# A change to a kernel

A Trainium2 kernel in Tile. Each change is traced through the code before it is run; then its result is given, and at the end why.

## The inputs

From the reference program:

~~~python
D_MODEL = 2048
BATCH = 1
SEQ = 256
DEPTH = 1
A_HEADS = 16
A_HEAD_DIM = 64
A_KV_GROUPS = 4
A_REP = A_HEADS // A_KV_GROUPS
A_WIDTH = A_HEADS * A_HEAD_DIM
A_KV_WIDTH = A_KV_GROUPS * A_HEAD_DIM
CMP_BLOCK = 32
CMP_STRIDE = 16
CMP_HIDDEN = 4 * A_HEAD_DIM
SEL_BLOCK = 64
SEL_TOPK = 16
SEL_QCHUNK = 32
WIN_SIZE = 512
FORCE_BONUS = 1.0e4
B_HEADS = 8
B_HEAD_DIM = 128
B_WIDTH = B_HEADS * B_HEAD_DIM
DILATION_PATTERNS = ((128, 1), (512, 4), (2048, 16))
BAND_BLOCK = 128
ROPE_THETA = 500000.0
ROPE_FRACTION = 4
EPS = 1e-6
NEG = -1e30
IN_SIZES = (A_WIDTH,) + (A_KV_WIDTH,) * 6 + (A_HEADS * 3, A_WIDTH) + (B_WIDTH,) * 4 + (D_MODEL, D_MODEL)
N_IN = sum(IN_SIZES)
IN_SPLITS = [int(s) for s in np.cumsum(IN_SIZES)[:-1]]
F32 = jnp.float32
CHUNK = 64
Q_BLOCK = 128
SSM_WIDTH = 1024
SSM_GROUP = 16
SSM_GROUPS = SSM_WIDTH // SSM_GROUP
SSM_STATE = 64
ATTN_WIDTH = 1024
N_HEADS = 8
HEAD_DIM = ATTN_WIDTH // N_HEADS // 2
V_DIM = 2 * HEAD_DIM
N_BUCKETS = 32
def setup_inputs(seed=0):
    out = dict(first_inputs(seed))
    for name, value in second_inputs(seed + 1).items():
        if name != "x":
            out[name + "_2"] = value
    return out
def setup_inputs(seed=0):
    import zlib
    import numpy as np
    out = dict(_drawn_inputs(seed))
    spreads = {}
    factors = {'b_ada': 3.169,
     'g_pre': 3.841,
     'g_post': 4.865,
     'pe_ck': 8.0,
     'pe_cv': 27.7,
     'norm1_w_2': 14.364,
     'lam_re_2': 64.0,
     'lam_im_2': 43.176,
     'log_step_2': 45.416,
     'ssm_b_re_2': 58.216,
     'ssm_b_im_2': 59.792,
     'ssm_c_re_2': 59.568,
     'ssm_c_im_2': 59.992,
     'b_glu_2': 35.889,
     'q_norm_w_2': 8.0,
     'k_norm_w_2': 8.0,
     'lambda_q1_2': 61.837,
     'lambda_k1_2': 26.921,
     'subln_w_2': 21.984,
     'norm2_w_2': 4.529,
     'lambda_q2_2': 8.0,
     'lambda_k2_2': 8.0}
    for name, (base, spread) in spreads.items():
        noise = np.random.default_rng([zlib.crc32(name.encode()), seed]).standard_normal(out[name].shape)
        drawn = base * np.exp(spread * noise) if base else spread * noise
        out[name] = __import__('jax').numpy.asarray(drawn.astype(out[name].dtype))
    for name, factor in factors.items():
        out[name] = (out[name] * factor).astype(out[name].dtype)
    return out
~~~

## The kernel

This version passes the check below. Parts that the changes do not touch are left out, as marked.

~~~python
import math
from contextlib import ExitStack
import numpy as np
import concourse.bass as bass
import concourse.tile as tile
from concourse import mybir
from concourse._compat import with_exitstack
F = mybir.dt.float32
R = mybir.dt.float32r
BF = mybir.dt.bfloat16
I32 = mybir.dt.int32
AF = mybir.ActivationFunctionType
ALU = mybir.AluOpType
AX = mybir.AxisListType
P = 128
S = 256
D = 2048
NEG = -1e30
TWO_PI = 2.0 * math.pi
MAGIC = 12582912.0
GELU_C = math.sqrt(2.0 / math.pi)
SUB, ADD, MUL, MAX = ALU.subtract, ALU.add, ALU.mult, ALU.max
def _pi_parts():
    parts, rest = [], np.longdouble("6.283185307179586476925286766559005768")
    for bits in (8, 9, 10):
        e = math.floor(math.log2(float(rest)))
        q = np.longdouble(2.0) ** (e - bits + 1)
        c = np.floor(rest / q) * q
        parts.append(float(c))
        rest = rest - c
    parts.append(float(np.float32(rest)))
    return parts
PI_PARTS = _pi_parts()
class K:
    def __init__(self, ctx, tc, a, out, dbg=None):
        self.tc, self.nc, self.a, self.out, self.dbg = tc, tc.nc, a, out, dbg
        self.lanes = [], []
        ec = ctx.enter_context
        self.cst = ec(tc.tile_pool(name="cst", bufs=1))
        self.wp = ec(tc.tile_pool(name="wp", bufs=1))
        self.io = ec(tc.tile_pool(name="io", bufs=1))
        self.sm = ec(tc.tile_pool(name="sm", bufs=4))
        self.ps = ec(tc.tile_pool(name="ps", bufs=1, space=bass.MemoryType.PSUM))
        self.dr = ec(tc.tile_pool(name="dr", bufs=1, space=bass.MemoryType.DRAM))
    def step(self):
        for lane in self.lanes:
            if lane:
                lane[0][2] += lane[0][1]
            while lane and lane[0][2] > 0:
                try:
                    lane[0][2] -= next(lane[0][0])
                except StopIteration:
                    lane.pop(0)
    def drain(self, lane=None):
        for q in self.lanes if lane is None else self.lanes[lane:lane + 1]:
            while q:
                for _ in q.pop(0)[0]:
                    pass
    def later(self, gen, rate, lane=0):
        self.lanes[lane].append([gen, rate, 0.0])
    def d(self, name, ap):
        if self.dbg is not None and name in self.dbg:
            self.nc.sync.dma_start(self.dbg[name], ap)
    def acc(self):
        return self.ps.tile([P, 512], F, tag="acc", name="acc", bufs=4)
    def pS(self):
        return self.ps.tile([P, 512], F, tag="pS", name="pS", bufs=2)
    def pT(self):
        return self.ps.tile([P, 512], F, tag="pT", name="pT", bufs=2)
    def ev(self, shape=(P, 512), dtype=F):
        return self.io.tile(list(shape), dtype, tag="ev", name="ev", bufs=3)
    def bv(self, shape=(P, 512), dtype=F):
        return self.io.tile(list(shape), dtype, tag="bv", name="bv", bufs=3)
    def small(self, n, name="small", shape=None):
        return self.sm.tile(shape or [P, n], F, tag=f"sm{n}", name=name, bufs=6)
    def split(self, n=2):
        wh = self.wp.tile([P, 2, 512], R, tag="wh", name="wh", bufs=3)
        wl = self.wp.tile([P, 2, 512], R, tag="wl", name="wl", bufs=3)
        return wh, wl
    def w32(self):
        return self.wp.tile([P, 4, 512], F, tag="w32", name="w32", bufs=3)
    def mm3(self, acc, xh, xl, wh, wl, start, stop):
        mm = self.nc.tensor.matmul
        mm(acc, xh, wh, start=start, stop=False)
        mm(acc, xh, wl, start=False, stop=False)
        mm(acc, xl, wh, start=False, stop=stop)
    def wunit(self, w, g, u):
        nc = self.nc
        w32 = self.w32()
        nc.sync.dma_start(w32, w[g, u])
        for h in range(2):
            wh, wl = self.split()
            src = w32[:, 2 * h:2 * h + 2, :]
            nc.scalar.copy(wh, src)
            nc.vector.tensor_tensor(wl, src, wh.bitcast(F), op=SUB)
            for kk in range(2):
                yield 4 * u + 2 * h + kk, wh[:, kk, :], wl[:, kk, :]
            self.step()
    def gemm(self, x, w, g, evac, units=None, k0=0, bank=None):
        xh, xl = x
        units = units if units is not None else range(w.shape[1])
        bank = bank or self.acc
        accs = [bank(), bank()]
        last = 4 * units[-1] + 3
        first = 4 * units[0]
        for u in units:
            for k, wh, wl in self.wunit(w, g, u):
                for t in range(2):
                    c = slice(t * P, t * P + P)
                    self.mm3(accs[t], xh[:, k - k0, c], xl[:, k - k0, c], wh, wl, k == first, k == last)
        for t in range(2):
            evac(t, accs[t])
# ... lines 113 to 115 left out
        accs = [self.acc(), self.acc()]
# ... lines 117 to 128 left out
    def transpose(self, dst, src, rows=P):
        self.nc.tensor.transpose(dst, src, self.ident[:rows, :rows])
    def t4(self, src):
        p = self.pT()
        for i in range(4):
            self.transpose(p[:, i * P:i * P + P], src[:, i * P:i * P + P])
        return p
    def hilo(self, h, l, src, scale=1.0):
        nc = self.nc
        if scale == 1.0:
            nc.scalar.copy(h, src)
            nc.vector.tensor_tensor(l, src, h.bitcast(F), op=SUB)
        else:
            nc.scalar.activation(h, src, AF.Copy, scale=scale)
            nc.vector.scalar_tensor_tensor(l, src, scale, h.bitcast(F), op0=MUL, op1=SUB)
    def rsqrt(self, out, ss, n, eps):
        w = ss.shape[-1]
        m = self.small(w, "ms", list(ss.shape))
        self.nc.vector.tensor_scalar(m, ss, 1.0 / n, eps, op0=MUL, op1=ADD)
        self.nc.gpsimd.tensor_tensor(out, m, self.mhalf[:, :w], op=ALU.pow)
    def sincos(self, sin, cos, ang, shape):
        nc, sm = self.nc, self.sm
        k = sm.tile(shape, F, tag="sck", name="sck", bufs=1)
        r = sm.tile(shape, F, tag="scr", name="scr", bufs=1)
# ... lines 153 to 164 left out
    def rope(self, x, cc, ss, half):
        nc = self.nc
        sh = list(x.shape)
        n = sh[1]
        t = self.sm.tile([P, n, 2 * half], F, tag="ropet", name="ropet", bufs=2)
        u = self.sm.tile([P, n, 2 * half], F, tag="ropeu", name="ropeu", bufs=2)
        b = [P, n, 2 * half]
        h = [P, n, half]
        nc.vector.tensor_tensor(t, x[:, :, :2 * half], cc.to_broadcast(b), op=MUL)
        nc.vector.tensor_tensor(u[:, :, :half], x[:, :, half:2 * half], ss[:, :, :half].to_broadcast(h), op=MUL)
        nc.vector.tensor_tensor(u[:, :, half:], x[:, :, :half], ss[:, :, half:].to_broadcast(h), op=MUL)
        nc.vector.tensor_tensor(x[:, :, :2 * half], t, u, op=ADD)
    def rope_tables(self, ang, n, half, name):
        nc = self.nc
        sn = self.sm.tile([P, n, half], F, tag=name + "sn", name="sn", bufs=1)
        cc = self.cst.tile([P, n, 2 * half], F, name=name + "cc")
        ss = self.cst.tile([P, n, 2 * half], F, name=name + "ss")
        self.sincos(sn, cc[:, :, :half], ang, [P, n, half])
        nc.vector.tensor_copy(cc[:, :, half:], cc[:, :, :half])
        nc.vector.tensor_scalar(ss[:, :, :half], sn, -1.0, None, op0=MUL)
        nc.vector.tensor_copy(ss[:, :, half:], sn)
        return cc, ss
    def consts(self):
# ... lines 188 to 192 left out
        self.ident = c.tile([P, P], F, name="ident")
        ld(self.ident, a["c_ident"])
        self.ccol = c.tile([P, 16], F, name="ccol")
        ld(self.ccol, a["c_cols"])
        self.vec = c.tile([P, 6, 16], F, name="vec")
        ld(self.vec, a["vecs"])
        self.ones = c.tile([P, P], F, name="ones")
        nc.vector.memset(self.ones, 1.0)
        self.mhalf = c.tile([P, 16], F, name="mhalf")
        nc.vector.memset(self.mhalf, -0.5)
    def tables(self, m):
        nc, a, c = self.nc, self.a, self.cst
        ld = nc.scalar.dma_start
        posi = c.tile([P, 3], I32, name="posi")
        ld(posi, a["pos"])
        inv = c.tile([P, 24], F, name="inv")
        ld(inv, a["c_inv"])
        cm = c.tile([P, 2, 2, 32], F, name="cmask")
        ld(cm, a["c_cmp"])
        self.cmask = cm
        rm = c.tile([P, 10], F, name="rmask")
        ld(rm, a["c_rows"])
        self.rmask = rm
        self.pe = c.tile([P, 2, 16], F, name="pe")
        ld(self.pe, a["pe"])
        self.identb = c.tile([P, P], BF, name="identb")
# ... lines 219 to 221 left out
        self.cnt = m.tile([P, S], F, name="cnt")
        nc.scalar.dma_start(self.cnt, a["c_cnt"])
        self.maska = m.tile([P, 2, P], BF, name="maska")
        nc.vector.tensor_copy(self.maska[:, 0, :], mb[:, :P])
        nc.vector.tensor_copy(self.maska[:, 1, :], mb[:, :P])
        self.maskb = m.tile([P, S], BF, name="maskb")
        nc.vector.tensor_copy(self.maskb, mb[:, P:384])
        posf = c.tile([P, 3], F, name="posf")
        nc.vector.tensor_copy(posf, posi)
        anga = c.tile([P, 3, 8], F, name="anga")
        angb = c.tile([P, 2, 16], F, name="angb")
# ... lines 233 to 236 left out
        self.ra = self.rope_tables(anga, 3, 8, "ra")
        self.rb = self.rope_tables(angb, 2, 16, "rb")
    def first(self):
        with ExitStack() as ctx:
            self._first(ctx)
    def _first(self, ctx):
        tc, nc, a = self.tc, self.nc, self.a
        m = ctx.enter_context(tc.tile_pool(name="b1", bufs=1))
        H = self.io.tile([P, 16, S], R, tag="H", name="hH")
        L = self.io.tile([P, 16, S], R, tag="L", name="hL")
        x = (H, L)
        crow = m.tile([1, D], F, tag="S9", name="crow")
        nc.sync.dma_start(crow, a["c_row"])
        ab = m.tile([P, 2, 4, 512], F, tag="S23", name="ab")
        ab = [ab[:, 0], ab[:, 1], m.tile([P, 4, 512], F, tag="S6", name="ab2")]
        nc.sync.dma_start(ab[0], a["w_ada_ss"][0, 0])
        xT = m.tile([P, 16, S], F, tag="S8", name="xT")
        for i in range(4):
            nc.sync.dma_start(xT[:, 4 * i:4 * i + 4, :], a["xT"][:, 4 * i:4 * i + 4, :])
        cb = m.tile([P, 4, 512], F, tag="S0", name="cb")
        for q in range(4):
            pc = self.pT()
            nc.tensor.matmul(pc, self.ones[:1, :], crow[:, q * 512:q * 512 + 512], start=True, stop=True)
            nc.scalar.copy(cb[:, q, :], pc)
        sq = m.tile([P, 2, 4, S], F, tag="S1", name="sq")
        for i in range(4):
            nc.scalar.activation(sq[:, min(i, 1)], xT[:, 4 * i:4 * i + 4, :], AF.Square)
            if i:
                nc.vector.tensor_tensor(sq[:, 0], sq[:, 0], sq[:, 1], op=ADD)
        sq = sq[:, 0]
        for w in (2, 1):
            nc.vector.tensor_tensor(sq[:, :w, :], sq[:, :w, :], sq[:, w:2 * w, :], op=ADD)
        pr = self.pT()
        for t in range(2):
            nc.tensor.matmul(pr[:, t:t + 1], sq[:, 0, t * P:t * P + P], self.ones[:, :1], start=True, stop=True)
        r = self.small(2, "r0")
        self.rsqrt(r, pr[:, :2], D, 1e-6)
        prb = self.pT()
        for t in range(2):
            dg = self.ev([P, P])
            nc.vector.tensor_scalar(dg, self.ident, r[:, t:t + 1], None, op0=MUL)
            nc.tensor.matmul(prb[:, t * P:t * P + P], self.ones, dg, start=True, stop=True)
        rb = m.tile([P, S], F, name="rbc")
        nc.scalar.copy(rb, prb[:, :S])
        b1 = self.cst.tile([P, 16], F, name="b1")
        nc.vector.tensor_scalar(b1, self.vec[:, 1, :], 1.0, None, op0=ADD)
        accs = [self.acc() for _ in range(4)] + [self.pS() for _ in range(2)]
        gs = m.tile([P, 16, 2], F, name="gs")
        parts = {}
        for tag, pool, gg in (("S1", m, (0, 1)), ("X", self.io, (2, 3)), ("S9", m, (4, 5))):
            pt = pool.tile([P, 2, 2, 512], F, tag=tag, name="part" + tag)
            for i, g in enumerate(gg):
                parts[g] = pt[:, i]
        def piece(g, units, add):
            pend = [self.pT(), self.pT()]
            lo, hi = 4 * units[0], 4 * units[-1] + 3
            for u in units:
                for k, wh, wl in self.wunit(a["w_in"], g, u):
                    for t in range(2):
                        c = slice(t * P, t * P + P)
                        self.mm3(pend[t], H[:, k, c], L[:, k, c], wh, wl, k == lo, k == hi)
            for t in range(2):
                if add:
                    nc.vector.tensor_tensor(parts[g][:, t, :], pend[t], parts[g][:, t, :], op=ADD)
                else:
                    nc.scalar.copy(parts[g][:, t, :], pend[t])
        pieces = {3: [(0, [0], 0)], 4: [(1, [0], 0)], 5: [(2, [0], 0)], 7: [(0, [1], 1), (1, [1], 1)],
                  8: [(2, [1], 1), (3, [0, 1], 0)], 9: [(4, [0, 1], 0)], 10: [(5, [0, 1], 0)],
                  11: [(0, [2], 1), (1, [2], 1)], 12: [(2, [2], 1), (3, [2], 1)], 13: [(4, [2], 1), (5, [2], 1)]}
        for j in range(16):
            for s in range(2):
                w = ab[(2 * j + s) % 3]
                if j or s:
                    nc.sync.dma_start(w, a["w_ada_ss"][j, s])
                pa = self.small(2, "pa")
                for q in range(2):
                    e = m.tile([P, 2, 512], F, tag="junk", name="junk")
                    nc.vector.scalar_tensor_tensor(e, w[:, 2 * q:2 * q + 2, :], 1.0, cb[:, 2 * q:2 * q + 2, :],
                                                   op0=MUL, op1=MUL, accum_out=pa[:, q:q + 1])
                if s == 0:
                    nc.vector.scalar_tensor_tensor(gs[:, j, 1:2], pa[:, 0:1], pa[:, 1:2], self.vec[:, 0, j:j + 1],
                                                   op0=ADD, op1=ADD)
                else:
                    nc.vector.scalar_tensor_tensor(gs[:, j, 0:1], pa[:, 0:1], pa[:, 1:2], b1[:, j:j + 1],
                                                   op0=ADD, op1=ADD)
                    nc.vector.tensor_tensor(gs[:, j, 0:1], gs[:, j, 0:1], self.vec[:, 2, j:j + 1], op=MUL)
            w = self.w32()
            nc.sync.dma_start(w[:, :3, :], a["w_in0"][j])
            halves = []
            for lo, n in ((0, 2), (2, 1)):
                wh, wl = self.split()
                nc.scalar.copy(wh[:, :n, :], w[:, lo:lo + n, :])
                nc.vector.tensor_tensor(wl[:, :n, :], w[:, lo:lo + n, :], wh[:, :n, :].bitcast(F), op=SUB)
                halves += [(wh[:, i, :], wl[:, i, :]) for i in range(n)]
            if j % 4 == 0:
                nc.vector.tensor_tensor(xT[:, j:j + 4, :], xT[:, j:j + 4, :],
                                        rb.unsqueeze(1).to_broadcast([P, 4, S]), op=MUL)
            xr = self.ev([P, S])
            nc.scalar.activation(xr, xT[:, j, :], AF.Identity, scale=gs[:, j, 0:1], bias=gs[:, j, 1:2])
            self.hilo(H[:, j, :], L[:, j, :], xr)
            for g in range(3):
                for t in range(2):
                    c = slice(t * P, t * P + P)
                    self.mm3(accs[2 * g + t], H[:, j, c], L[:, j, c], *halves[g], j == 0, j == 15)
            for p in pieces.get(j, ()):
                piece(*p)
        def second_half(g, evac):
            def ev(t, acc):
                nc.vector.tensor_tensor(parts[g][:, t, :], acc, parts[g][:, t, :], op=ADD)
                evac(t, parts[g][:, t, :])
            self.gemm(x, a["w_in"], g, ev, units=[3])
        self.tables(m)
        kc2 = m.tile([P, 2, 4, S], F, tag="S0", name="kc2")
        qk = m.tile([P, 2, 8, S], F, tag="S23", name="qk")
        qaT = qk[:, 0]
        kT = qk[:, 1].rearrange("p (g b) s -> p g b s", b=2)
        vA = m.tile([P, 2, 2, S], F, name="vA")
# ... lines 354 to 372 left out
        win = a["w_in"]
        def roped_T(dst, g, nh, tab, half):
            def evac(t, acc):
                e = self.ev()
                nc.scalar.copy(e, acc)
                self.rope(e.rearrange("p (h d) -> p h d", h=nh), tab[0][:, t:t + 1, :], tab[1][:, t:t + 1, :], half)
                p4 = self.t4(e)
                nc.vector.tensor_copy(dst[:, 4 * g:4 * g + 4, t * P:t * P + P], p4.rearrange("p (g q) -> p g q", g=4))
            return evac
        def ga_gates():
            wga = self.w32()
            nc.sync.dma_start(wga.rearrange("p a b -> p (a b)")[:, :768], a["w_ga"])
            wh, wl = self.split()
            src = wga.rearrange("p a b -> p (a b)")[:, :768]
            whv = wh.rearrange("p a b -> p (a b)")[:, :768]
            wlv = wl.rearrange("p a b -> p (a b)")[:, :768]
            nc.scalar.copy(whv, src)
            nc.vector.tensor_tensor(wlv, src, whv.bitcast(F), op=SUB)
            pg = self.pT()
            for k in range(16):
                c = slice(48 * k, 48 * k + 48)
                o = pg[:48, :S]
                nc.tensor.matmul(o, whv[:, c], H[:, k, :], start=k == 0, stop=False)
                nc.tensor.matmul(o, wlv[:, c], H[:, k, :], start=False, stop=False)
                nc.tensor.matmul(o, whv[:, c], L[:, k, :], start=False, stop=k == 15)
            gaT = m.tile([48, S], F, name="gaT")
            nc.scalar.copy(gaT, pg[:48, :S])
            pg2 = self.pT()
            for t in range(2):
                self.transpose(pg2[:, t * 64:t * 64 + 48], gaT[:, t * P:t * P + P], 48)
            gate = m.tile([P, 2, 48], F, name="gate")
            nc.scalar.activation(gate, pg2[:, :128].rearrange("p (t n) -> p t n", t=2)[:, :, :48], AF.Tanh, scale=0.5)
            nc.vector.tensor_scalar(gate, gate, 0.5, 0.5, op0=MUL, op1=ADD)
            return gate
        gacc = None
        def gate_row(gacc):
            for k in range(16):
# ... lines 410 to 412 left out
                for q in range(4):
                    c = slice(q * 512, q * 512 + 512)
                    if k == 0:
                        nc.vector.tensor_scalar(gacc[:, c], wv[:, c], self.ccol[:, k:k + 1], None, op0=MUL)
                    else:
                        nc.vector.scalar_tensor_tensor(gacc[:, c], wv[:, c], self.ccol[:, k:k + 1], gacc[:, c],
                                                       op0=MUL, op1=ADD)
                    yield 0.6
            for n in range(4):
                c = slice(n * 512, n * 512 + 512)
                pg = self.pT()
                nc.tensor.matmul(pg, self.ones, gacc[:, c], start=True, stop=True)
                bg = self.bv()
                nc.sync.dma_start(bg, a["b_gate"][:, c].to_broadcast([P, 512]))
                gp = self.bv()
                nc.sync.dma_start(gp, a["g_post"][:, c].to_broadcast([P, 512]))
                nc.vector.tensor_tensor(bg, pg, bg, op=ADD)
                nc.vector.tensor_tensor(gacc[:, c], bg, gp, op=MUL)
                yield 1.2
        for g in range(2):
            second_half(g, roped_T(qaT, g, 8, self.ra, 8))
        gate = ga_gates()
        box = {}
        self.later(self.compress(m, kc2, box), 1.0)
        def silu_T(dst, g):
            def evac(t, acc):
                th = self.ev()
                nc.scalar.activation(th, acc, AF.Tanh, scale=0.5)
                nc.vector.scalar_tensor_tensor(th, th, 1.0, acc, op0=ADD, op1=MUL)
                p4 = self.t4(th)
                nc.scalar.activation(dst[:, 4 * g:4 * g + 4, t * P:t * P + P],
                                     p4.rearrange("p (g q) -> p g q", g=4), AF.Copy, scale=0.5)
            return evac
        zaT = m.tile([P, 8, S], F, tag="S6", name="zaT")
        for g in range(2):
            second_half(2 + g, silu_T(zaT, g))
        self.drain()
        oa = self.io.tile([P, 2, 8, S], R, tag="X", name="oa")
        self.later(self.attn_a(m, oa, qaT, kT, vA, box["kcT"], box["vV"], gate, zaT), 0.9)
        qbT = m.tile([P, 8, S], F, tag="S1", name="qbT")
        for g in range(2):
            second_half(4 + g, roped_T(qbT, g, 4, self.rb, 16))
        kbT = m.tile([P, 8, S], F, tag="S0", name="kbT")
        vB = m.tile([P, 2, 1024], F, tag="S9", name="vB")
        for g in range(2):
            self.gemm(x, win, 6 + g, roped_T(kbT, g, 4, self.rb, 16))
        for g in range(2):
            self.gemm(x, win, 8 + g, lambda t, acc, g=g: nc.scalar.copy(vB[:, t, g * 512:g * 512 + 512], acc))
        self.drain()
        zbT = m.tile([P, 8, S], F, tag="S6", name="zbT")
        for g in range(2):
            self.gemm(x, win, 10 + g, silu_T(zbT, g))
        ob = m.tile([P, 2, 8, S], R, tag="S23", name="ob")
        self.drain()
        self.later(self.attn_b(m, ob, qbT, kbT, vB, zbT), 1.2)
        tma = m.tile([P, 2, D], F, tag="S8", name="tma")
        for n in range(4):
            c = slice(n * 512, n * 512 + 512)
            self.gemm(x, win, 12 + n, lambda t, acc: nc.scalar.activation(tma[:, t, c], acc, AF.Tanh, scale=0.5))
        self.drain()
        self.d("oa", oa.bitcast(F)[:, 0])
        self.d("ob", ob.bitcast(F)[:, 0])
        gacc = m.tile([P, D], F, tag="S9", name="gacc")
        for n in range(4):
            c = slice(n * 512, n * 512 + 512)
            tb = {}
            def ev_mb(t, acc):
                tb[t] = m.tile([P, 512], F, tag="pts", name="tmb", bufs=2)
                nc.scalar.activation(tb[t], acc, AF.Tanh, scale=0.5)
            def ev_a(t, acc):
                nc.vector.scalar_tensor_tensor(tma[:, t, c], tma[:, t, c], 1.0, acc, op0=ADD, op1=MUL)
            def ev_b(t, acc):
                nc.vector.scalar_tensor_tensor(tb[t], tb[t], 1.0, acc, op0=ADD, op1=MUL)
                nc.vector.tensor_tensor(tma[:, t, c], tma[:, t, c], tb[t], op=ADD)
# ... lines 487 to 492 left out
        H2 = self.io.tile([P, 16, S], R, tag="H", name="mH")
        L2 = self.io.tile([P, 16, S], R, tag="L", name="mL")
# ... lines 495 to 500 left out
        x1 = self.x1 = self.io.tile([P, 2, D], F, tag="X", name="x1")
        nc.sync.dma_start(x1, a["x"])
        og = m.tile([P, 2, D], F, tag="S8", name="og")
        ss = self.cst.tile([P, 2, 4], F, name="ss0")
        for n in range(4):
            c = slice(n * 512, n * 512 + 512)
            def ev_o(t, acc):
                j = self.ev()
                nc.scalar.activation(j, acc, AF.Square, accum_out=ss[:, t, n:n + 1])
                nc.vector.tensor_tensor(og[:, t, c], acc, gacc[:, c], op=MUL)
# ... lines 511 to 515 left out
        H3 = self.io.tile([P, 16, S], R, tag="H", name="x1H")
        L3 = self.io.tile([P, 16, S], R, tag="L", name="x1L")
        ss1 = self.cst.tile([P, 2, 4], F, name="ss1")
# ... lines 519 to 526 left out
    def norm_T(self, H, L, n, t, src, v, ss):
        nc = self.nc
        p4 = self.t4(src)
        j = self.ev()
        nc.scalar.activation(j, src, AF.Square, accum_out=ss[:, t, n:n + 1])
        e = self.ev([P, 4, P])
        sc = self.vec[:, v, 4 * n:4 * n + 4].unsqueeze(2).to_broadcast([P, 4, P])
        nc.vector.tensor_tensor(e, p4.rearrange("p (g q) -> p g q", g=4), sc, op=MUL)
        cc = slice(t * P, t * P + P)
        self.hilo(H[:, 4 * n:4 * n + 4, cc], L[:, 4 * n:4 * n + 4, cc], e)
    def norm_r(self, ss):
        nc = self.nc
        r = self.cst.tile([P, 3, 2], F, name="rn")
        s1 = self.small(2, "s1")
        nc.vector.tensor_reduce(s1, ss, axis=AX.X, op=ADD)
        self.rsqrt(r[:, 0, :], s1, D, 1e-6)
        nc.vector.tensor_scalar(r[:, 1, :], r[:, 0, :], 0.5, None, op0=MUL)
        return r
    def gelu2(self, y, tmp, shape):
        nc = self.nc
        nc.vector.tensor_tensor(tmp, y, y, op=MUL)
        nc.vector.tensor_scalar(tmp, tmp, 0.044715, 1.0, op0=MUL, op1=ADD)
        nc.vector.tensor_tensor(tmp, tmp, y, op=MUL)
        nc.scalar.activation(tmp, tmp, AF.Tanh, scale=GELU_C)
        nc.vector.scalar_tensor_tensor(y, tmp, 1.0, y, op0=ADD, op1=MUL)
    def compress(self, m, kc2, box):
        nc, a = self.nc, self.a
        blk = m.tile([P, 2, 16, 4, 16], F, tag="S1", name="blk")
        nc.vector.memset(blk[:, :, :, :, 15:16], 0.0)
        for br in range(2):
            for g in range(4):
                for hf in range(2):
                    pp = slice(64 * hf, 64 * hf + 64)
                    src = kc2[pp, br, g, hf:hf + 1]
                    win = bass.AP(tensor=src.tensor, offset=src.offset, ap=[list(src.ap[0]), [2, 16], [16, 15]])
                    pe = self.pe[pp, br, :].unsqueeze(2).to_broadcast([64, 16, 15])
                    nc.vector.tensor_tensor(blk[pp, br, :, g, :15], win, pe, op=ADD)
                yield 0.7
        w2 = m.tile([P, 2, 2, 64], F, name="wc2")
        nc.scalar.dma_start(w2, a["w_c2"])
        kcT = m.tile([P, P], F, name="kcT")
        vV = m.tile([P, 8, P], F, tag="junk", name="vV")
        ph = self.pS()
        for u in range(2):
            ws = []
# ... lines 572 to 591 left out
        for br in range(2):
            pt = hT2[:, :, 64 * br:64 * br + 64]
            if br == 0:
                hT = m.tile([P, 2, 4, 2, 16], F, tag="hT", name="hTk")
# ... lines 596 to 602 left out
                kk = m.tile([P, 1, 64], F, name="kcr")
                nc.scalar.copy(kk[:, 0, :], pk[:, :64])
                self.rope(kk, self.ra[0][:, 2:3, :], self.ra[1][:, 2:3, :], 8)
                kb = m.tile([P, 2, 64], F, name="kcb")
# ... lines 607 to 612 left out
            else:
                hT = m.tile([P, 2, 2, 2, 4, 16], F, tag="hT", name="hTv")
# ... lines 615 to 630 left out
    def attn_a(self, m, oa, qaT, kT, vA, kcT, vV, gate, zaT):
        nc = self.nc
        pcT = m.tile([P, 2, 2, P], F, name="pcT")
        for t in range(2):
            sc = m.tile([P, 16, 16], F, tag="csc", name="csc", bufs=1)
# ... lines 636 to 661 left out
        for pr in range(8):
            g = pr // 2
            for t in range(2):
# ... lines 665 to 671 left out
                for h2 in range(2):
# ... lines 673 to 679 left out
                    p = m.tile([P, 2, nk], F, tag="p", name="p", bufs=2)
# ... lines 681 to 693 left out
                    pts = m.tile([P, n, P], F, tag="pts", name="pts", bufs=2)
# ... lines 695 to 710 left out
    def attn_b(self, m, ob, qbT, kbT, vB, zbT):
        nc = self.nc
        sc = 128.0 ** -0.5
        for h in range(8):
            pts = m.tile([P, 3, P], F, tag="pts", name="pts", bufs=2)
            for t in range(2):
# ... lines 717 to 725 left out
                p = m.tile([P, nk], F, tag="p", name="p", bufs=2)
# ... lines 727 to 746 left out
    def second(self):
        with ExitStack() as ctx:
            self._second(ctx)
    def ssm_pre(self, m, co):
        nc, a = self.nc, self.a
        q = m.tile([P, 3, 32], F, tag="TW", name="ssmq", bufs=2)
        nc.scalar.dma_start(q, a["ssm_q"])
        bb = m.tile([P, 2, 32, 16], F, name="ssmb")
        nc.scalar.dma_start(bb.rearrange("p r i c -> p r (i c)"), a["ssm_b"])
        cm = m.tile([P, 2, 32, 16], F, name="ssmc")
        nc.scalar.dma_start(cm.rearrange("p r i c -> p r (i c)"), a["ssm_c"])
        dg = m.tile([P, 24], F, name="ssmd")
        nc.scalar.dma_start(dg, a["ssm_dk"])
        zs = [m.tile([P, 2, 4, 2, 16], F, name=f"z{i}") for i in range(1)]
        kd = [m.tile([P, 2, P], F, name=f"kd{i}") for i in range(1)]
# ... lines 762 to 765 left out
        TT = nc.vector.tensor_tensor
        nc.vector.tensor_scalar(lr, lr, -1e-4, None, op0=ALU.min)
        nc.scalar.activation(ls, ls, AF.Exp)
        w = m.tile([P, 10, 32], F, tag="TW", name="ssmw", bufs=2)
# ... lines 770 to 775 left out
        A = m.tile([P, 2, 32, 8], F, name="apow")
# ... lines 777 to 805 left out
        A8 = m.tile([P, 3, 32], F, name="apow8")
# ... lines 807 to 820 left out
    def ssm(self, m, ud, co, yT, yhl):
        nc = self.nc
        A, A8, bb, cm, dg, zs, kd = co
        TT = nc.vector.tensor_tensor
# ... lines 825 to 828 left out
        U2 = m.tile([P, 8, 16, 16], F, tag="Y2", name="U2")
# ... lines 830 to 832 left out
        uE = m.tile([P, 2, 2048], F, tag="S23", name="uE")
        u3 = uE[:, 0, :].rearrange("p (b q c) -> p b q c", b=16, q=4)
        E = uE[:, 1, :].rearrange("p (c r i) -> p c r i", r=2, i=32)
# ... lines 836 to 844 left out
        for e in range(8):
            W = m.tile([P, 1152], F, tag="VW", name="W", bufs=2)[:, :1024].rearrange(
# ... lines 847 to 858 left out
            WT = m.tile([P, 2, 4, P], F, tag="TW", name="WT", bufs=2)
# ... lines 860 to 876 left out
        for c in range(2, 32):
            t0 = m.tile(b2, F, tag="sc0", name="sc0", bufs=2)
            t1 = m.tile(b2, F, tag="sc1", name="sc1", bufs=2)
# ... lines 880 to 884 left out
        Y2 = m.tile([P, 8, 16, 16], F, tag="Y2", name="Y2")
        def taps(e, then):
            V = m.tile([P, 1152], F, tag="VW", name="V", bufs=2).rearrange("p (r q l c) -> p r q l c", r=2, q=4, l=9)
# ... lines 888 to 912 left out
            kw = self.dr.tile([P, S], F, name=f"kw{e}")
# ... lines 914 to 916 left out
        def toeplitz(kw):
            T = m.tile([P, 8, P], F, tag="TW", name="T", bufs=2)
            k0 = kw[0:1, 0:1]
            for l in range(8):
                nc.sync.dma_start(T[16 * l:16 * l + 16],
                                  bass.AP(tensor=k0.tensor, offset=k0.offset + 16 * (l + 1),
                                          ap=[[S, 16], [16 * S, 8], [1, P]]))
            return T
# ... lines 925 to 939 left out
        held = None
        for e in range(8):
            T = []
# ... lines 943 to 947 left out
        for b in range(2):
            y = m.tile([P, 1152], F, tag="VW", name="yT", bufs=2)[:, :1024].rearrange("p (q n) -> p q n", q=4)
# ... lines 950 to 957 left out
        y2 = m.tile([P, 2, 8, S], R, tag="S23", name="yhl")
# ... lines 959 to 964 left out
    def _second(self, ctx):
        tc, nc, a = self.tc, self.nc, self.a
        m = ctx.enter_context(tc.tile_pool(name="b2", bufs=1))
        x, win, r1 = self.x, a["w_in_2"], self.r1
        x1 = self.x1
        self.xd = self.dr.tile([P, 2, D], F, name="xd")
        hb = m.tile([P, 8], F, name="hb")
        nc.scalar.dma_start(hb, a["ssm_bg"])
        nc.vector.tensor_scalar(hb, hb, 0.5, None, op0=MUL)
        ud = self.dr.tile([S, 1024], F, name="ud")
        def ev_u(g):
            def evac(t, acc):
                e = self.ev()
                nc.scalar.activation(e, acc, AF.Copy, scale=r1[:, 0, t:t + 1])
                nc.gpsimd.dma_start(ud[t * P:t * P + P, 512 * g:512 * g + 512], e)
            return evac
# ... lines 981 to 989 left out
        ls = m.tile([P, 2], F, name="lams")
        nc.vector.tensor_reduce(ls, lp, axis=AX.X, op=ADD)
        nc.scalar.activation(ls, ls, AF.Exp)
        nlam = m.tile([P, 1], F, name="nlam")
        nc.vector.tensor_tensor(nlam, ls[:, 1:2], ls[:, 0:1], op=SUB)
        nc.vector.tensor_scalar(nlam, nlam, -(0.8 - 0.6), None, op0=ADD)
        qkw = m.tile([P, 3], F, name="qkw")
        nc.scalar.dma_start(qkw, a["qk_w"])
        wq = m.tile([P, 2], F, name="wq")
        nc.vector.tensor_scalar(wq[:, 0:1], qkw[:, 0:1], qkw[:, 1:2], 64.0 ** -0.5, op0=MUL, op1=MUL)
        nc.vector.tensor_scalar(wq[:, 1:2], qkw[:, 2:3], 1.0 - (0.8 - 0.6), None, op0=MUL)
        rel = m.tile([32, 8], F, name="rel")
        nc.scalar.dma_start(rel, a["rel"])
        hot = m.tile([32, 512], F, tag="S8", name="hot")
        nc.scalar.dma_start(hot, a["c_hot"])
        anti = m.tile([P, P], F, name="anti")
# ... lines 1006 to 1010 left out
        bd = self.dr.tile([8, 512], F, name="bd")
        nc.scalar.dma_start(bd, bv)
        nc.gpsimd.dma_start(self.xd, x1)
        qk = self.io.tile([P, 2, 8, S], F, tag="X", name="qk2")
        qT, kT = qk[:, 0], qk[:, 1]
        v2 = m.tile([P, 2, 1024], F, name="v2")
        def ev_qk(dst, g, w):
            def evac(t, acc):
                e = self.ev([P, 8, 64])
                ef = e.rearrange("p h d -> p (h d)")
                nc.scalar.activation(ef, acc, AF.Copy, scale=r1[:, 0, t:t + 1])
                sq = self.ev([P, 8, 64])
                nc.scalar.activation(sq.rearrange("p h d -> p (h d)"), acc, AF.Square, scale=r1[:, 0, t:t + 1])
                ss = self.small(8, "qks")
                nc.vector.tensor_reduce(ss, sq, axis=AX.X, op=ADD)
                rq = self.small(8, "qkr")
                self.rsqrt(rq, ss, 64, 1e-6)
                nc.vector.tensor_tensor(e, e, rq.unsqueeze(2).to_broadcast([P, 8, 64]), op=MUL)
                p4 = self.t4(ef)
                d = dst[:, 4 * g:4 * g + 4, t * P:t * P + P]
                pv = p4.rearrange("p (g q) -> p g q", g=4)
                if w is None:
                    nc.vector.tensor_copy(d, pv)
                else:
                    nc.scalar.activation(d, pv, AF.Copy, scale=w)
            return evac
        ya = m.tile([P, 2, 8, S], R, tag="S8", name="ya")
# ... lines 1038 to 1045 left out
        tg = self.dr.tile([8, 2, P, 512], F, name="tg")
        for n in range(8):
            def ev_gate(t, acc):
                e = self.ev()
                nc.scalar.activation(e, acc, AF.Tanh, scale=r1[:, 1, t:t + 1])
                nc.gpsimd.dma_start(tg[n, t], e)
            self.gemm(x, win, 8 + n, ev_gate)
        self.drain(0)
        def gates(n):
            gt = [self.ev(), self.ev()]
            for t in range(2):
                nc.sync.dma_start(gt[t], tg[n, t])
            return gt
        m1 = self.io.tile([P, 2, D], F, tag="X", name="m1")
# ... lines 1060 to 1062 left out
            def ev_pa(t, acc):
                nc.vector.scalar_tensor_tensor(m1[:, t, c], gt[t], 1.0, acc, op0=ADD, op1=MUL)
# ... lines 1065 to 1067 left out
        y2 = m.tile([P, 2, 8, S], R, tag="S8", name="y2")
        for g in range(2):
            def ev_glu(n, acc):
                k = 4 * g + n
                e = self.ev([P, S])
                nc.scalar.activation(e, acc, AF.Tanh, scale=0.5, bias=hb[:, k:k + 1])
                nc.vector.scalar_tensor_tensor(e, e, 1.0, yT[k % 2][:, k // 2, :], op0=ADD, op1=MUL)
                self.hilo(y2[:, 0, k, :], y2[:, 1, k, :], e, 0.25)
            self.gemm_b(yhl, a["w_glu_2"], g, ev_glu)
        self.d("y2", y2.bitcast(F)[:, 0])
        H = self.io.tile([P, 16, S], R, tag="H", name="m2H")
        L = self.io.tile([P, 16, S], R, tag="L", name="m2L")
# ... lines 1080 to 1082 left out
            def ev_ps(t, acc):
                nc.vector.scalar_tensor_tensor(gt[t], gt[t], 1.0, acc, op0=ADD, op1=MUL)
                nc.vector.tensor_tensor(gt[t], gt[t], m1[:, t, c], op=ADD)
                p4 = self.t4(gt[t])
                cc = slice(t * P, t * P + P)
                self.hilo(H[:, 4 * n:4 * n + 4, cc], L[:, 4 * n:4 * n + 4, cc],
                          p4.rearrange("p (g q) -> p g q", g=4), 0.5)
            self.gemm((y2[:, 0], y2[:, 1]), a["w_proj_ssm_2"], n, ev_ps)
        H2 = self.io.tile([P, 16, S], R, tag="H", name="x2H")
        L2 = self.io.tile([P, 16, S], R, tag="L", name="x2L")
        ss = self.cst.tile([P, 2, 4], F, name="ss2")
        x1 = self.x1 = self.io.tile([P, 2, D], F, tag="X", name="x2")
# ... lines 1095 to 1097 left out
            def ev_o(t, acc):
                nc.vector.tensor_tensor(x1[:, t, c], acc, x1[:, t, c], op=ADD)
# ... lines 1100 to 1106 left out
    def attn_d(self, m, h4, ya, qT, kT, v2, nlam, wq, bd, anti):
        nc = self.nc
        if True:
            eo = [m.tile([P, 512], F, tag="eo", name="eo", bufs=2) for _ in range(2)]
            for hh in range(4):
# ... lines 1112 to 1117 left out
                bias = m.tile([P, P + S], F, tag="bias", name="bias")
# ... lines 1119 to 1121 left out
                p = m.tile([P, 2, P + S], F, tag="p", name="p", bufs=2)
# ... lines 1123 to 1150 left out
                pts = m.tile([P, 3, P], F, tag="pts", name="pts", bufs=1)
# ... lines 1152 to 1181 left out
        nc.scalar.activation(d, o, AF.Square, scale=2.0 ** -70)
# ... lines 1183 to 1198 left out
        nc.vector.tensor_tensor(o, o, r1.unsqueeze(2).to_broadcast(b), op=MUL)
    def ffn(self):
        with ExitStack() as ctx:
            tc, nc, a = self.tc, self.nc, self.a
            m = ctx.enter_context(tc.tile_pool(name="ff", bufs=1))
            x, r2, x2 = self.x, self.r2, self.x1
            base = 0
            for part, nf in enumerate((6, 5)):
                aT = m.tile([P, 2, 4 * nf, S], R, tag="aT", name="aT")
                for f in range(nf):
                    sg = {}
                    def ev_g(t, acc):
                        sg[t] = m.tile([P, 512], F, tag="sg", name="sg", bufs=4)
                        nc.scalar.activation(sg[t], acc, AF.Silu, scale=r2[:, 0, t:t + 1])
                    def ev_u(t, acc):
                        nc.vector.scalar_tensor_tensor(sg[t], acc, r2[:, 0, t:t + 1], sg[t], op0=MUL, op1=MUL)
                        p4 = self.t4(sg[t])
                        cc = slice(t * P, t * P + P)
                        self.hilo(aT[:, 0, 4 * f:4 * f + 4, cc], aT[:, 1, 4 * f:4 * f + 4, cc],
                                  p4.rearrange("p (g q) -> p g q", g=4))
# ... lines 1219 to 1222 left out
                    def ev_d(t, acc):
                        nc.vector.tensor_tensor(x2[:, t, c], acc, x2[:, t, c], op=ADD)
                        if part == 1:
                            nc.sync.dma_start(self.out[t, :, c], x2[:, t, c])
# ... lines 1227 to 1230 left out
def kernel_body(ctx: ExitStack, tc: tile.TileContext, a, out, dbg=None):
    k = K(ctx, tc, a, out, dbg)
    k.consts()
    k.first()
    k.second()
    k.ffn()
def _blocked(w):
    kk, n = w.shape
    return np.ascontiguousarray(w.reshape(kk // 512, 4, P, n // 512, 512).transpose(3, 0, 2, 1, 4))
def _cols(v):
    return v.reshape(-1, P).T
# ... lines 1242 to 1249 left out
    def cnt(dist):
        return np.where(dist >= 0, (dist <= 128).astype(f) + (dist % 4 == 0) + (dist % 16 == 0), 0.0).astype(f)
# ... lines 1252 to 1267 left out
def _lay(i):
    sq = {k: np.asarray(v)[0] if np.asarray(v).ndim > 1 and k not in ("c", "positions", "rel_bias_2") else np.asarray(v)
          for k, v in i.items()}
# ... lines 1271 to 1288 left out
    parts = np.split(sq["w_in"], np.cumsum(sizes)[:-1], axis=1)
# ... lines 1290 to 1300 left out
    def gp(v):
        return v.reshape((32, 2) + v.shape[1:]).reshape((32, P) + v.shape[2:])
# ... lines 1303 to 1310 left out
    o["ssm_dk"] = np.concatenate([dk, np.tile(np.eye(16, dtype=np.float32), (8, 1))], axis=1)
    o["qk_w"] = np.stack([np.tile(sq["q_norm_w_2"], 2), np.tile(sq["k_norm_w_2"], 2), sq["subln_w_2"]], axis=1)
# ... lines 1313 to 1319 left out
def kernel(**inputs):
# ... lines 1321 to 1325 left out
    for name, v in lay.items():
        arrays[f"in_{name}_dram"] = v
        args[name] = nc.dram_tensor(f"in_{name}_dram", v.shape, mybir.dt.from_np(v.dtype), kind="ExternalInput").ap()
    out = nc.dram_tensor("out_0_dram", (2, P, D), F, kind="ExternalOutput").ap()
# ... lines 1330 to 1334 left out
~~~

## The check

Each version is built for the chip and then run in the instruction-level simulator with its race detector on. The run must end, and the outputs must be finite and agree with the reference within bounds. A version can fail by a data race, a semaphore race, a deadlock, NaN or inf, wrong values, a read of memory that it has not written, or a refusal by the build. The simulator fills memory that was never written with NaN and refuses most reads of bytes that still belong to an earlier tile. Tile gives a tile its slot at its first write; tiles of one tag take their slots in the order in which the code first writes them, while other ready work may be reordered; a deadlock over slots is found when the kernel is built. The race detector takes semaphore waits and drains, with what follows from them, as order. Queue order serves between TensorE's matmuls and transposes, except in the row-tile case below; on another engine it does not order a compute instruction's write after an earlier compute instruction's read, whatever the distance. It also counts as data races, when nothing orders them, two engines on one PSUM bank and 32-partition quadrant, reads included; two matmuls from different row tiles of one tiling mode into one bank and quadrant; and two Pool instructions in which different Q7 cores both read or both write the same 16 partitions, the cores being counted from each operand's start partition. A wait on an engine's compute instruction covers its earlier compute instructions. Most reads of SBUF or PSUM bytes last written under another tensor's name are refused, padding included.

## Change 1, to the kernel above

~~~diff
--- before.py
+++ after.py
@@ -249,64 +249,23 @@
         nc.sync.dma_start(crow, a["c_row"])
         ab = m.tile([P, 2, 4, 512], F, tag="S23", name="ab")
         ab = [ab[:, 0], ab[:, 1], m.tile([P, 4, 512], F, tag="S6", name="ab2")]
-        nc.sync.dma_start(ab[0], a["w_ada_ss"][0, 0])
+        for s in range(2):
+            nc.sync.dma_start(ab[s], a["w_ada_ss"][0, s])
         xT = m.tile([P, 16, S], F, tag="S8", name="xT")
         for i in range(4):
             nc.sync.dma_start(xT[:, 4 * i:4 * i + 4, :], a["xT"][:, 4 * i:4 * i + 4, :])
         cb = m.tile([P, 4, 512], F, tag="S0", name="cb")
         for q in range(4):
-            pc = self.pT()
+            pc = self.pT() if q % 2 == 0 else self.pS()
             nc.tensor.matmul(pc, self.ones[:1, :], crow[:, q * 512:q * 512 + 512], start=True, stop=True)
             nc.scalar.copy(cb[:, q, :], pc)
-        sq = m.tile([P, 2, 4, S], F, tag="S1", name="sq")
-        for i in range(4):
-            nc.scalar.activation(sq[:, min(i, 1)], xT[:, 4 * i:4 * i + 4, :], AF.Square)
-            if i:
-                nc.vector.tensor_tensor(sq[:, 0], sq[:, 0], sq[:, 1], op=ADD)
-        sq = sq[:, 0]
-        for w in (2, 1):
-            nc.vector.tensor_tensor(sq[:, :w, :], sq[:, :w, :], sq[:, w:2 * w, :], op=ADD)
-        pr = self.pT()
-        for t in range(2):
-            nc.tensor.matmul(pr[:, t:t + 1], sq[:, 0, t * P:t * P + P], self.ones[:, :1], start=True, stop=True)
-        r = self.small(2, "r0")
-        self.rsqrt(r, pr[:, :2], D, 1e-6)
-        prb = self.pT()
-        for t in range(2):
-            dg = self.ev([P, P])
-            nc.vector.tensor_scalar(dg, self.ident, r[:, t:t + 1], None, op0=MUL)
-            nc.tensor.matmul(prb[:, t * P:t * P + P], self.ones, dg, start=True, stop=True)
-        rb = m.tile([P, S], F, name="rbc")
-        nc.scalar.copy(rb, prb[:, :S])
         b1 = self.cst.tile([P, 16], F, name="b1")
         nc.vector.tensor_scalar(b1, self.vec[:, 1, :], 1.0, None, op0=ADD)
-        accs = [self.acc() for _ in range(4)] + [self.pS() for _ in range(2)]
         gs = m.tile([P, 16, 2], F, name="gs")
-        parts = {}
-        for tag, pool, gg in (("S1", m, (0, 1)), ("X", self.io, (2, 3)), ("S9", m, (4, 5))):
-            pt = pool.tile([P, 2, 2, 512], F, tag=tag, name="part" + tag)
-            for i, g in enumerate(gg):
-                parts[g] = pt[:, i]
-        def piece(g, units, add):
-            pend = [self.pT(), self.pT()]
-            lo, hi = 4 * units[0], 4 * units[-1] + 3
-            for u in units:
-                for k, wh, wl in self.wunit(a["w_in"], g, u):
-                    for t in range(2):
-                        c = slice(t * P, t * P + P)
-                        self.mm3(pend[t], H[:, k, c], L[:, k, c], wh, wl, k == lo, k == hi)
-            for t in range(2):
-                if add:
-                    nc.vector.tensor_tensor(parts[g][:, t, :], pend[t], parts[g][:, t, :], op=ADD)
-                else:
-                    nc.scalar.copy(parts[g][:, t, :], pend[t])
-        pieces = {3: [(0, [0], 0)], 4: [(1, [0], 0)], 5: [(2, [0], 0)], 7: [(0, [1], 1), (1, [1], 1)],
-                  8: [(2, [1], 1), (3, [0, 1], 0)], 9: [(4, [0, 1], 0)], 10: [(5, [0, 1], 0)],
-                  11: [(0, [2], 1), (1, [2], 1)], 12: [(2, [2], 1), (3, [2], 1)], 13: [(4, [2], 1), (5, [2], 1)]}
-        for j in range(16):
+        def modulation(j):
             for s in range(2):
                 w = ab[(2 * j + s) % 3]
-                if j or s:
+                if j:
                     nc.sync.dma_start(w, a["w_ada_ss"][j, s])
                 pa = self.small(2, "pa")
                 for q in range(2):
@@ -320,6 +279,55 @@
                     nc.vector.scalar_tensor_tensor(gs[:, j, 0:1], pa[:, 0:1], pa[:, 1:2], b1[:, j:j + 1],
                                                    op0=ADD, op1=ADD)
                     nc.vector.tensor_tensor(gs[:, j, 0:1], gs[:, j, 0:1], self.vec[:, 2, j:j + 1], op=MUL)
+        modulation(0)
+        sq = m.tile([P, 2, 4, S], F, tag="S1", name="sq")
+        pr = [self.pT(), self.pT()]
+        for i in range(4):
+            nc.scalar.activation(sq[:, i % 2], xT[:, 4 * i:4 * i + 4, :], AF.Square)
+            for k in range(4):
+                for t in range(2):
+                    nc.tensor.matmul(pr[t][:, :1], sq[:, i % 2, k, t * P:t * P + P], self.ones[:, :1],
+                                     start=i + k == 0, stop=i + k == 6)
+        r = self.small(2, "r0")
+        for t in range(2):
+            self.rsqrt(r[:, t:t + 1], pr[t][:, :1], D, 1e-6)
+        prb = self.pT()
+        for t in range(2):
+            dg = self.ev([P, P])
+            nc.vector.tensor_scalar(dg, self.ident, r[:, t:t + 1], None, op0=MUL)
+            nc.tensor.matmul(prb[:, t * P:t * P + P], self.ones, dg, start=True, stop=True)
+        rb = m.tile([P, S], F, name="rbc")
+        nc.scalar.copy(rb, prb[:, :S])
+        accs = [self.acc() for _ in range(4)] + [self.pS() for _ in range(2)]
+        parts = {}
+        for tag, pool, gg in (("X", self.io, (0, 1, 2, 3)), ("S9", m, (4, 5)), ("S1", m, (6, 7))):
+            pt = pool.tile([P, len(gg), 2, 512], F, tag=tag, name="part" + tag)
+            for i, g in enumerate(gg):
+                parts[g] = pt[:, i]
+        def piece(g, lo, hi):
+            pend = [self.pT(), self.pT()]
+            for k0 in range(lo, hi, 4):
+                n = min(4, hi - k0)
+                w32 = self.w32()
+                nc.sync.dma_start(w32[:, :n, :], a["w_in"][g, k0 // 4][:, k0 % 4:k0 % 4 + n, :])
+                for h in range(0, n, 2):
+                    wh, wl = self.split()
+                    nc.scalar.copy(wh, w32[:, h:h + 2, :])
+                    nc.vector.tensor_tensor(wl, w32[:, h:h + 2, :], wh.bitcast(F), op=SUB)
+                    for i in range(2):
+                        k = k0 + h + i
+                        for t in range(2):
+                            c = slice(t * P, t * P + P)
+                            self.mm3(pend[t], H[:, k, c], L[:, k, c], wh[:, i], wl[:, i], k == lo, k == hi - 1)
+            for t in range(2):
+                if lo:
+                    nc.vector.tensor_tensor(parts[g][:, t, :], pend[t], parts[g][:, t, :], op=ADD)
+                else:
+                    nc.scalar.copy(parts[g][:, t, :], pend[t])
+        pieces = {3: [(0, 0, 4), (1, 0, 4)], 4: [(2, 0, 4), (3, 0, 4)], 5: [(4, 0, 4), (5, 0, 4)], 6: [(6, 0, 4), (7, 0, 4)], 7: [(0, 4, 8), (1, 4, 8)], 8: [(2, 4, 8), (3, 4, 8)], 9: [(4, 4, 8), (5, 4, 8)], 10: [(6, 4, 8), (7, 4, 8)], 11: [(0, 8, 12), (1, 8, 12)], 12: [(2, 8, 12), (3, 8, 12)], 13: [(4, 8, 12), (5, 8, 12)], 14: [(6, 8, 12), (7, 8, 12)]}
+        for j in range(16):
+            if j:
+                modulation(j)
             w = self.w32()
             nc.sync.dma_start(w[:, :3, :], a["w_in0"][j])
             halves = []
@@ -328,12 +336,10 @@
                 nc.scalar.copy(wh[:, :n, :], w[:, lo:lo + n, :])
                 nc.vector.tensor_tensor(wl[:, :n, :], w[:, lo:lo + n, :], wh[:, :n, :].bitcast(F), op=SUB)
                 halves += [(wh[:, i, :], wl[:, i, :]) for i in range(n)]
-            if j % 4 == 0:
-                nc.vector.tensor_tensor(xT[:, j:j + 4, :], xT[:, j:j + 4, :],
-                                        rb.unsqueeze(1).to_broadcast([P, 4, S]), op=MUL)
             xr = self.ev([P, S])
-            nc.scalar.activation(xr, xT[:, j, :], AF.Identity, scale=gs[:, j, 0:1], bias=gs[:, j, 1:2])
-            self.hilo(H[:, j, :], L[:, j, :], xr)
+            nc.vector.scalar_tensor_tensor(xr, xT[:, j, :], gs[:, j, 0:1], rb, op0=MUL, op1=MUL)
+            nc.scalar.activation(H[:, j, :], xr, AF.Identity, bias=gs[:, j, 1:2])
+            nc.vector.scalar_tensor_tensor(L[:, j, :], xr, gs[:, j, 1:2], H[:, j, :].bitcast(F), op0=ADD, op1=SUB)
             for g in range(3):
                 for t in range(2):
                     c = slice(t * P, t * P + P)
@@ -449,13 +455,13 @@
         self.drain()
         oa = self.io.tile([P, 2, 8, S], R, tag="X", name="oa")
         self.later(self.attn_a(m, oa, qaT, kT, vA, box["kcT"], box["vV"], gate, zaT), 0.9)
+        kbT = m.tile([P, 8, S], F, tag="S0", name="kbT")
+        for g in range(2):
+            second_half(6 + g, roped_T(kbT, g, 4, self.rb, 16))
         qbT = m.tile([P, 8, S], F, tag="S1", name="qbT")
         for g in range(2):
             second_half(4 + g, roped_T(qbT, g, 4, self.rb, 16))
-        kbT = m.tile([P, 8, S], F, tag="S0", name="kbT")
         vB = m.tile([P, 2, 1024], F, tag="S9", name="vB")
-        for g in range(2):
-            self.gemm(x, win, 6 + g, roped_T(kbT, g, 4, self.rb, 16))
         for g in range(2):
             self.gemm(x, win, 8 + g, lambda t, acc, g=g: nc.scalar.copy(vB[:, t, g * 512:g * 512 + 512], acc))
         self.drain()
~~~

### Trace

1. The diff, hunk by hunk.
- The ada prefetch now loads both `ab[0]` and `ab[1]` (tag S23) for `j = 0`.
- `cb` broadcasts alternate between `pT` and `pS` banks.
- The old sum of squares, `rb`, `accs`, `parts` and `piece` are moved or rewritten. `modulation(j)` becomes a function, and its load guard becomes `if j`.
- The sum of squares becomes TensorE accumulation into `pr[0]` and `pr[1]`, in two `pT` banks. `rsqrt` is called on one column at a time.
- `parts` becomes X: groups 0-3, S9: groups 4 and 5, S1: groups 6 and 7. `piece(g, lo, hi)` and `pieces` have new ranges.
- The `xT` scaling by `rb` is folded into `xr`. `H` takes the bias on ScalarE, and `L` is formed with the add and subtract on VectorE.
- The later stage runs `second_half(6 + g, ...)` for `kbT` (S0) first, then `second_half(4 + g, ...)` for `qbT` (S1). The full gemms of groups 6 and 7 go.

2. Does every `ab` slot hold the right weights? For `j = 0`, slots 0 and 1 are preloaded with s = 0 and 1. For `j = 1`, `(2 + s) % 3` gives 2 then 0, both loaded by `if j`. For `j = 15`, 30 and 31 give 0 and 1, loaded there too. Each `w` is written before it is read, and the write-after-read waits are Tile's. Closed.

3. Are the `cb` banks safe? q = 0 and 2 take `pT`, q = 1 and 3 take `pS`; each tag has two buffers. Each is a single start/stop matmul evacuated by `nc.scalar.copy`. `accs` takes the two `pS` slots later, once those copies release them. Closed.

4. Are the new accumulation flags right? `i + k == 0` holds only at i = 0, k = 0. `i + k == 6` holds only at i = 3, k = 3. Each t has its own bank, so one group's start cannot clear the other's bits; the PSUM page of the Trainium skill says a first matmul clears the whole 2 KiB bank over the quadrants written. Sixteen matmuls per t sum 16 × 128 = 2048 squares, matching `D`. `sq[:, i % 2]` is rewritten at i = 2 after the matmuls of i = 0, a tracked dependency. Closed.

5. Does `rsqrt` on one column work? `ss` is `pr[t][:, :1]`, so w = 1 and `small(1, "ms", [P, 1])` opens or shares a tiny tag. VectorE reads PSUM into `m`, and GpSimd only sees `m`, `mhalf` and `r`, all in SBUF. Both columns of `r` are written before `dg` reads them. Closed.

6. Is the modulated value unchanged? Before: `(xT*rb)*g + b`. Now: `xr = xT*g*rb`, `H = round(xr + b)`, and `L = (xr + b) - H`. `gs[:, j, :]` is written by `modulation(j)` before use, and `rb` spans 256 columns like `xT[:, j, :]`. Only rounding differs. All operands are in SBUF. Closed.

7. Do the pieces cover k once each? Groups 0-7 each get 0-4, 4-8 and 8-12, and `second_half` adds `units=[3]`, k 12-15. Group 6: j = 6, 10, 14; at j = 14 it needs `H` up to 11, written. Group 0: j = 3 needs `H` 0-3, written just above in that trip. `if lo` copies the first and adds the later ones. `k == hi - 1` stops at 3, 7 and 11. Closed.

8. Do the part tiles fit and outlive their uses? X is 4 × 2 × 512 × 4 bytes = 16 KiB per partition, equal to `oa` at 2 × 8 × 256 × 4. Groups 0-3 are consumed by `second_half(0..3)` before `oa` is written. S9 (4 and 5) is consumed before `vB` in code order. S1 has `bufs=1` from pool `b1`, and its users in write order must be listed: `sq`, `partS1` (first write at j = 6), then what?

9. `compress` holds `blk = m.tile([P, 2, 16, 4, 16], F, tag="S1", name="blk")`, followed at once by `nc.vector.memset(blk[:, :, :, :, 15:16], 0.0)`. It is queued with `self.later(self.compress(m, kc2, box), 1.0)` before the `zaT` loop, stepped inside `second_half(2 + g, ...)`, and finished by the `self.drain()` before `oa`. So the S1 order is `sq`, `partS1`, `blk`, `qbT`. In the old code `partS1` held groups 0 and 1, finished by `second_half(0)` and `second_half(1)`, ahead of `compress`. Now it holds groups 6 and 7, read by `second_half(6 + g, ...)`, written after that drain. `blk` therefore needs the only slot while `partS1` still has accesses to come in the code.

10. Could the scheduler run `second_half(6)` and `(7)` early and free S1? To release `partS1`, all four (g, t) adds and the four `nc.scalar.copy(e, acc)` that read it must run. Each copy writes an `ev` tile, and `ev` has 3 buffers. The fourth copy needs the first `e` released, which needs its `self.rope(...)` and `t4`.

11. `rope` writes `ropet` and `ropeu`, `bufs=2`, in code order. `compress` itself calls `self.rope(kk, self.ra[0][:, 2:3, :], ...)` earlier in the code, so its `ropet` must be first written before that of group 6. `kk` comes from `pk`, the compressed key product; the lines joining `blk` to `pk` are left out in `compress`, but its only printed source of window data is `blk`. So that rope waits on `blk`, `blk` on the release of `partS1`, that release on the fourth copy, the fourth copy on a rope of group 6, and that rope on the `ropet` order behind `compress`. The cycle closes whatever the reordering.

12. A second knot points the same way: `kbT` (S0) waits for `kc2` (S0), whose reads are the `win` adds that write `blk`. The t4 results of group 6 cannot be copied out of `pT` until then.

13. The remaining place, `qbT` after `kbT`: S1 and S0 are separate tags, and `qbT` would follow `blk`. Nothing new there.

14. Forecast: the arithmetic, flags and coverage hold. The lifetime of `partS1` in S1 crosses `blk`, the sole slot's next owner, whose work must precede the reads that would free it. That slot cycle is met at build time, before any value is computed, so a deadlock is expected.

Verdict before the run: it deadlocks (chance of passing: 3 in 100).

### Result

The version deadlocked.

~~~text
DeadlockException: Deadlock detected!
Tile blk_2222 (needed by I-2223, InstMemset from kernel.py::561) is waiting for a slot of tag 'S1' of pool 'b1' (bufs=1); all of that tag's slots are held by partS1_193.
Tile w32_2359 (needed by I-2360, InstDMACopy from kernel.py::580) is waiting for a slot of tag 'w32' (without tag= or offset=, a tile's tag is its name) of pool 'wp' (bufs=3); all of that tag's slots are held by w32_2337, w32_2339, w32_2357.
If the tiles on a line above must be live at the same time, raise bufs= for their tag or give some of them another tag.
  line 1336, in kernel: with tile.TileContext(nc, schedule_with_timeline_sim=True) as tc:
~~~

## Trying a fix

Step 9 found it: `blk_2222`'s memset waits for tag `S1` of pool `b1`, whose only slot `partS1_193` holds for groups 6 and 7. The `w32_2359` line most likely only follows. Groups 0 and 1 fit `S1`; groups 6 and 7 need `X`, read before `oa`.

~~~diff
--- before.py
+++ after.py
@@ -301,5 +301,5 @@
         accs = [self.acc() for _ in range(4)] + [self.pS() for _ in range(2)]
         parts = {}
-        for tag, pool, gg in (("X", self.io, (0, 1, 2, 3)), ("S9", m, (4, 5)), ("S1", m, (6, 7))):
+        for tag, pool, gg in (("X", self.io, (2, 3, 6, 7)), ("S9", m, (4, 5)), ("S1", m, (0, 1))):
             pt = pool.tile([P, len(gg), 2, 512], F, tag=tag, name="part" + tag)
             for i, g in enumerate(gg):
@@ -454,9 +454,9 @@
             second_half(2 + g, silu_T(zaT, g))
         self.drain()
-        oa = self.io.tile([P, 2, 8, S], R, tag="X", name="oa")
-        self.later(self.attn_a(m, oa, qaT, kT, vA, box["kcT"], box["vV"], gate, zaT), 0.9)
         kbT = m.tile([P, 8, S], F, tag="S0", name="kbT")
         for g in range(2):
             second_half(6 + g, roped_T(kbT, g, 4, self.rb, 16))
+        oa = self.io.tile([P, 2, 8, S], R, tag="X", name="oa")
+        self.later(self.attn_a(m, oa, qaT, kT, vA, box["kcT"], box["vV"], gate, zaT), 0.9)
         qbT = m.tile([P, 8, S], F, tag="S1", name="qbT")
         for g in range(2):
~~~

Groups 0 and 1 leave `S1` before `compress` is queued. Groups 2, 3, 6 and 7 leave `X` before `oa` is first written, and `kbT` still follows the drain that ends the reads of `kc2`. Tile sizes stay at 16 and 8 KiB. The remaining risk is a fault in the rewritten statistics or pieces that the deadlock hid, or a left-out user of these tags; both look small. Chance of passing: 86 in 100.

The patched version passed the check.

The run confirms that with groups 0 and 1 in `S1`, and groups 6 and 7 read before `oa`, both waits are gone; no chip ran it. The patch cures the fault, keeping every partial sum but giving up the interleaving of `attn_a` with `second_half(6 + g, ...)`. The cause's "groups 6 and 7 need `X`" is too strong: their own tag would serve, at 8 KiB more per partition, if that fits. The `w32_2359` reading guessed at left-out lines of `compress`, and "only follows" is too weak: in code order that tile stands ahead of the `w32` tiles of groups 6 and 7, so its wait also keeps their last reads of `partS1` from running.

## Why change 1 failed

The deciding rule comes from the check: a tile takes its slot at its first write, and tiles of one tag are first written in code order. With `bufs=1`, every use of one owner must therefore be able to finish without work that depends on the next owner.

On a chip. The build stops while the instructions are being ordered, so no program exists and nothing reaches a chip.

The trace in hindsight. The forecast was right. Steps 8 and 9 decided it, and the result settles that wait by name.

Step 10 holds in "four `nc.scalar.copy(e, acc)` that read it", since `second_half` passes `parts[g][:, t, :]`, but it leaves out that the release also needs the accumulation of k 12-15, whose `w32` tiles are first written after those of `compress`; the message shows a `w32` wait, not the `ev` or `ropet` chain. So step 11's closing link is a possible one, not the one reported, and it rested on left-out lines of `compress`. Step 12's S0 wait is real, yet the patched version keeps `kbT` and `kc2` in S0, so it is no knot by itself. Step 7 has `H` 0-3 written in the trip j = 3; only `H[:, 3, :]` is, the others in trips 0 to 2, which does not change its conclusion.

To carry over. When a change gives a `bufs=1` tag's tile new contents with later readers, list that tag's tiles in first-write order, generators queued with `later` included, and check that each one's last use can run without work that waits on the next one's first write. A last use that the code writes after that first write needs its own chain of waits traced.
